# A change to a kernel

A Trainium2 kernel in raw Bass. Each change is traced through the code before it is run; then its result is given, and at the end why.

## The inputs

From the reference program:

~~~python
D_MODEL = 1024
BATCH = 1
SEQ = 512
DEPTH = 1
HEAD_DIM = 64
N_HEADS_A = 8
N_KV_A = 2
GROUP_A = N_HEADS_A // N_KV_A
N_HEADS_B = 8
WINDOW = 128
WIN_BLOCK = 128
T5_BUCKETS = 32
T5_MAX_DIST = 128
GRID_W = 64
NA_ROWS = 8
NA_COLS = 16
PEER_HEADS = 8
PEER_KEYS = 128
N_EXPERTS = PEER_KEYS * PEER_KEYS
PEER_QDIM = 256
PEER_HALF = PEER_QDIM // 2
PEER_TOPK = 16
PEER_CHUNK = 128
EPS = 1e-6
NEG = -1e30
W_QA = N_HEADS_A * HEAD_DIM
W_KVA = N_KV_A * HEAD_DIM
W_B = N_HEADS_B * HEAD_DIM
D_MIX = W_QA + W_B
D_IN = W_QA + 2 * W_KVA + 3 * W_B
IN_SPLITS = [W_QA, W_QA + W_KVA, W_QA + 2 * W_KVA, W_QA + 2 * W_KVA + W_B, W_QA + 2 * W_KVA + 2 * W_B]
A_Q_HEADS = 8
A_KV_HEADS = 2
A_GROUP = A_Q_HEADS // A_KV_HEADS
B_HEADS = 4
B_V_DIM = 2 * HEAD_DIM
A_Q = A_Q_HEADS * HEAD_DIM
A_KV = A_KV_HEADS * HEAD_DIM
B_QK = B_HEADS * 2 * HEAD_DIM
B_V = B_HEADS * B_V_DIM
MIX_WIDTH = A_Q + B_V
IN_WIDTH = A_Q + 2 * A_KV + 2 * B_QK + B_V
D_FF = 4 * D_MODEL
ROPE_THETA = 10000.0
def setup_inputs(seed=0):
    out = dict(first_inputs(seed))
    for name, value in second_inputs(seed + 1).items():
        if name != "x":
            out[name + "_2"] = value
    return out
def setup_inputs(seed=0):
    import zlib
    import numpy as np
    out = dict(_drawn_inputs(seed))
    spreads = {}
    factors = {'norm1_g': 4.501,
     'sink_a': 8.0,
     'out_norm_a': 4.168,
     'out_norm_b': 4.125,
     'a_q_norm_g_2': 8.0,
     'a_k_norm_g_2': 8.0,
     'b_q_norm_g_2': 5.29,
     'b_k_norm_g_2': 7.051,
     'lambda_q1_2': 5.926,
     'lambda_k1_2': 4.593,
     'lambda_q2_2': 4.564,
     'lambda_k2_2': 8.0}
    for name, (base, spread) in spreads.items():
        noise = np.random.default_rng([zlib.crc32(name.encode()), seed]).standard_normal(out[name].shape)
        drawn = base * np.exp(spread * noise) if base else spread * noise
        out[name] = __import__('jax').numpy.asarray(drawn.astype(out[name].dtype))
    for name, factor in factors.items():
        out[name] = (out[name] * factor).astype(out[name].dtype)
    return out
~~~

## The kernel

This version passes the check below. Parts that the changes do not touch are left out, as marked.

~~~python
from contextlib import ExitStack
import numpy as np
import concourse.bass as bass
from concourse import mybir
F32 = mybir.dt.float32
U32 = mybir.dt.uint32
BF16 = mybir.dt.bfloat16
F32R = mybir.dt.float32r
ALU = mybir.AluOpType
ACT = mybir.ActivationFunctionType
AX = mybir.AxisListType
D = 1024
S = 512
NT = 4
KB = 256
EPS = 1e-6
NEG = -1e30
LOW = -3.0e38
RING = 6
D_FF = 4096
LAMBDA_INIT = 0.8 - 0.6 * 1.0
class Lane:
    def __init__(self, sem, eng, serial=False):
        self.sem = sem
        self.eng = eng
        self.serial = serial
        self.count = 0
        self.waited = {}
    def wait(self, *tokens):
        for token in tokens:
            if token is None:
                continue
            if isinstance(token, list):
                self.wait(*token)
                continue
            sem, value = token
            if self.waited.get(sem.name, 0) < value:
                self.waited[sem.name] = value
                if self.eng is not None:
                    self.eng.wait_ge(sem, value)
    def do(self, fn, *waits, apart=False):
        self.wait(*waits)
        if self.serial and self.count and not apart:
            self.wait((self.sem, self.count))
        self.count += 1
        if self.eng is not None:
            fn(self.eng).then_inc(self.sem, 1)
        return (self.sem, self.count)
    def quiet(self, fn, *waits):
        self.wait(*waits)
        if self.eng is not None:
            fn(self.eng)
class Landing:
    def __init__(self, sem):
        self.sem = sem
        self.count = 0
    def load(self, lane, out, in_, *waits):
        lane.wait(*waits)
        self.count += 16
        if lane.eng is not None:
            lane.eng.dma_start(out, in_).then_inc(self.sem, 16)
        return (self.sem, self.count)
    def gather(self, lane, out, table, idx, *waits):
        lane.wait(*waits)
        self.count += 16
        if lane.eng is not None:
            lane.eng.indirect_dma_start(out, None, table, bass.IndirectOffsetOnAxis(ap=idx, axis=0)).then_inc(self.sem, 16)
        return (self.sem, self.count)
class Bank:
    def __init__(self, t):
        self.t = t
        self.drained = []
        self.held = False
N_DMA_SEMS = 64
PARTS = [(36, 16), (52, 16)] + [(kb, 8) for kb in (68, 76, 84, 92, 100, 108, 116, 124, 164, 172, 180, 188)]
def block_program(nc, a, out):
    with ExitStack() as ctx:
        sems = {n: ctx.enter_context(nc.semaphore(n)) for n in ("pe", "act", "dve", "pool")}
        dma_sems = [ctx.enter_context(nc.semaphore(f"dma{n}")) for n in range(N_DMA_SEMS)]
        parts = {}
        for kb, size in PARTS:
            with nc.sbuf_tensor(f"before{kb}", [128, kb * KB], F32):
                with nc.sbuf_tensor(f"part{kb}", [128, size * KB], F32R) as t:
                    parts[kb] = t[:, :]
        arena_t = ctx.enter_context(nc.sbuf_tensor("arena", [128, 196 * KB], F32))
        smalls_t = ctx.enter_context(nc.sbuf_tensor("smalls", [128, 8 * KB + 128], F32))
        uint_t = ctx.enter_context(nc.sbuf_tensor("uint", [128, 768], U32))
        psum = [ctx.enter_context(nc.psum_tensor(f"bank{n}", [128, 512], F32)) for n in range(8)]
        mem = (sems, dma_sems, arena_t[:, :], parts, smalls_t[:, :], uint_t[:, :], psum)
        block = ctx.enter_context(nc.Block())
        @block.sync
        def _(e):
            plan(a, out, mem, "sp", e)
        @block.scalar
        def _(e):
            plan(a, out, mem, "act", e)
        @block.vector
        def _(e):
            plan(a, out, mem, "dve", e)
        @block.gpsimd
        def _(e):
            plan(a, out, mem, "pool", e)
        @block.tensor
        def _(e):
            plan(a, out, mem, "pe", e)
def plan(a, out, mem, live, eng):
    sems, dma_sems, arena, parts, smalls, uint, psum = mem
    pe = Lane(sems["pe"], eng if live == "pe" else None)
    act = Lane(sems["act"], eng if live == "act" else None, serial=True)
    dve = Lane(sems["dve"], eng if live == "dve" else None, serial=True)
    pool = Lane(sems["pool"], eng if live == "pool" else None)
    sp = Lane(None, eng if live == "sp" else None)
    names = [0]
    def landing():
        names[0] += 1
        return Landing(dma_sems[names[0] - 1])
    def at(kb, words):
        lo = int(kb * KB)
        return arena[:, lo:lo + words]
    banks = [Bank(t) for t in psum]
    turn = [0]
    def bank(among=(2, 3, 4, 5, 6, 7)):
        while True:
            turn[0] += 1
            b = banks[among[turn[0] % len(among)]]
            if not b.held:
                return b
    def hold():
        b = bank()
        b.held = True
        return b
    def release(b, t):
        b.held = False
        b.drained = [t]
    x = at(0, 4096).rearrange("p (i d) -> p i d", i=NT)
    slot = [at(16 + 4 * n, 1024) for n in range(5)]
    w_in = at(36, 18 * 1024).rearrange("p (k n) -> p k n", k=8)
    ada_w = [at(108 + 8 * n, 2048).rearrange("p (k n) -> p k n", k=8) for n in range(8)]
    qz = at(124, 16 * 512).rearrange("p (m z t) -> p m z t", m=8, z=2)
    kT = at(156, 5 * 512).rearrange("p (m t) -> p m t", m=5)
    v1 = at(166, 4 * 640).rearrange("p (i n) -> p i n", i=NT)
    cb = at(176, 1024).rearrange("p (k n) -> p k n", k=8)
    hT = at(180, 4096).rearrange("p (k t) -> p k t", k=8)
    w_out = at(36, 8192).rearrange("p (k n) -> p k n", k=8)
    bias_a = at(68, 8 * 384).rearrange("p (h j) -> p h j", h=8)
    bias_b = [at(80 + 2 * n, 512) for n in range(4)]
    keysT = [at(84, 1024), at(104, 1024)]
    o = at(180, 4096).rearrange("p (i d) -> p i d", i=NT)
    prob = [at(108 + 2 * n, 512) for n in range(4)]
    probT = [at(116 + 2 * n, 512).rearrange("p (k q) -> p k q", k=4) for n in range(3)]
    junk = at(88, 1024)
    tmp = at(92, 1024)
# ... lines 153 to 158 left out
    qryT = [at(80 + 2 * n, 512).rearrange("p (m t) -> p m t", m=4) for n in range(2)]
    ring = [at(kb, 2048) for kb in (36, 44, 52, 60, 88, 96)]
    used = [0]
    def small(words):
        lo = used[0]
        used[0] += words
        assert used[0] <= 8 * KB + 128
        return smalls[:, lo:lo + words]
    ident = small(128)
    eps = small(1)
    one = small(128)
    brow = [at(32 + n, 256) if n < 4 else at(24 + n, 256) for n in range(8)]
    c_col = small(8)
    c_tmp = small(8)
    sink = small(8)
    gain_o = small(8)
    stats = small(64)
    mx = small(64).rearrange("p (i h) -> p i h", i=NT)
    nm = small(64).rearrange("p (i h) -> p i h", i=NT)
    rs = small(64).rearrange("p (i h) -> p i h", i=NT)
    iota = small(16)
    gate_w = [small(128) for _ in range(2)]
# ... lines 181 to 186 left out
    idx = [uint[:, 512:640], uint[:, 640:768]]
    l_const = landing()
    l_x = [landing() for _ in range(NT)]
    l_c = landing()
    t_c = l_c.load(sp, c_col, a["c"])
    t_x = [l_x[i].load(sp, x[:, i, :], a["x"][128 * i:128 * i + 128, :]) for i in range(NT)]
    l_g1 = landing()
    t_g1 = l_g1.load(sp, slot[0], a["norm1_g"].partition_broadcast(128))
    l_const.load(act, ident, a["ident"])
    l_const.load(act, iota, a["iota"].partition_broadcast(128))
    l_const.load(act, sink, a["sink"].partition_broadcast(128))
    t_const = l_const.load(act, gain_o, a["gain_o"])
    t_ones = [dve.do(lambda e: e.memset(one, 1.0)), dve.do(lambda e: e.memset(eps, EPS))]
    t = act.do(lambda e: e.activation(c_tmp, c_col, ACT.Exp, scale=-1.0), t_c)
    t = dve.do(lambda e: e.tensor_scalar(c_tmp, c_tmp, 1.0, None, ALU.add), t, t_c)
    t = dve.do(lambda e: e.reciprocal(c_tmp, c_tmp), t)
    t = dve.do(lambda e: e.tensor_tensor(c_tmp, c_tmp, c_col, ALU.mult), t)
    t_cb = dve.do(lambda e: e.tensor_copy(cb, c_tmp.unsqueeze(2).to_broadcast([128, 8, 128])), t)
    l_ada = [landing() for _ in range(8)]
    l_brow = [landing() for _ in range(8)]
    l_win = [landing() for _ in range(2)]
    ada_read = [None] * 8
    landed = {}
    def ada_place(n):
        return n if n < 8 else n % 2
    def load_ada(n):
        s = ada_place(n)
        cols = slice(256 * n, 256 * n + 256)
        tw = l_ada[s].load(sp, ada_w[s], a["w_ada"][:, cols].rearrange("(k p) n -> p k n", p=128), ada_read[s])
        tb = l_brow[s].load(sp, brow[s][0:1, :], a["b_ada"][:, cols], ada_read[s])
        landed[n] = [tw, tb]
    def ada_matmul(n):
        s = ada_place(n)
        b = bank()
        for k in range(8):
            pe.quiet(lambda e: e.matmul(b.t[:, 0:256], cb[:, k, :], ada_w[s][:, k, :], start=(k == 0), stop=False),
                     t_cb, landed[n], b.drained)
        ada_read[s] = pe.do(lambda e: e.matmul(b.t[:, 0:256], one[0:1, :], brow[s][0:1, :], start=False, stop=True), t_ones)
        return b, ada_read[s]
    ada_sum = [at(34 + n, 256) for n in range(2)]
    sum_read = [None, None]
    summed = {}
    def ada_columns(n):
        s, v = ada_place(n), ada_sum[n % 2]
        t = dve.do(lambda e: e.tensor_scalar(v, ada_w[s][:, 0, :], c_tmp[:, 0:1], None, ALU.mult), landed[n], t_cb, sum_read[n % 2])
        for k in range(1, 8):
            t = dve.do(lambda e: e.scalar_tensor_tensor(v, ada_w[s][:, k, :], c_tmp[:, k:k + 1], v, ALU.mult, ALU.add), t)
        ada_read[s] = summed[n] = dve.do(lambda e: e.tensor_tensor(v[0:1, :], v[0:1, :], brow[s][0:1, :], ALU.add), t)
    def ada_total(n):
        if n < 8:
            return ada_matmul(n)
        b = bank()
        sum_read[n % 2] = pe.do(lambda e: e.matmul(b.t[:, 0:256], one, ada_sum[n % 2], start=True, stop=True),
                                summed[n], t_ones, b.drained)
        return b, sum_read[n % 2]
    def shift_chunk(n, dst, free):
        b, t = ada_total(n)
        b.drained = [act.do(lambda e: e.activation(dst, b.t[:, 0:256], ACT.Copy), t, free)]
        return b.drained[0]
    def scale_chunk(n, gain, free):
        b, t = ada_total(n)
        b.drained = [dve.do(lambda e: e.scalar_tensor_tensor(gain, b.t[:, 0:256], 1.0, gain, ALU.add, ALU.mult), t, free)]
        return b.drained[0]
    H = [slice(0, 512), slice(512, 1024)]
    Q = [slice(256 * n, 256 * n + 256) for n in range(4)]
    for n in range(8):
        load_ada(n)
    win_v = a["w_in"].rearrange("(k p) n -> p k n", p=128)
    t_win = [l_win[n].load(sp, w_in[:, 4 * n:4 * n + 4, :], win_v[:, 4 * n:4 * n + 4, :]) for n in range(2)]
    t_ada = []
    for n in range(8):
        t_ada.append(shift_chunk(n, slot[1][:, Q[n]], None) if n < 4 else scale_chunk(n, slot[0][:, Q[n - 4]], t_g1))
    sum_read[:] = [ada_read[2], ada_read[3]]
    load_ada(8)
    load_ada(9)
    def inverse_rms(ss, width, *waits):
        t = act.do(lambda e: e.activation(ss, ss, ACT.Sqrt, bias=eps, scale=1.0 / width), t_ones, *waits)
        return dve.do(lambda e: e.reciprocal(ss, ss), t)
    def inverse_rms_steps(ss, width, *waits):
        t = act.do(lambda e: e.activation(ss, ss, ACT.Sqrt, bias=eps, scale=1.0 / width), t_ones, *waits)
        yield
        return dve.do(lambda e: e.reciprocal(ss, ss), t)
    def sum_squares(src, scratch, dst, *waits):
        return act.do(lambda e: e.activation(scratch, src, ACT.Square, accum_out=dst), *waits)
    ss1 = stats[:, 0:4]
    for i in range(NT):
        t = sum_squares(x[:, i, :], slot[2], ss1[:, i:i + 1], t_x[i])
    t_r1 = inverse_rms(ss1, D, t)
    def transpose_blocks(src, n, copy_to, waits, lanes):
        done = []
        for f in range(0, n, 4):
            b = bank()
            m = min(4, n - f)
            for q in range(m):
                fn = lambda e, q=q: e.transpose(b.t[:, 128 * q:128 * q + 128], src[:, 128 * (f + q):128 * (f + q) + 128], ident)
                if q < m - 1:
                    pe.quiet(fn, waits, t_const, b.drained)
                else:
                    t = pe.do(fn, waits, t_const, b.drained)
            view = b.t[:, 0:128 * m].rearrange("p (k q) -> p k q", k=m)
            b.drained = [copy_to(f, m, view, t, lanes[(f // 4) % len(lanes)])]
            done += b.drained
        return done
    def copy(lane, dst, src, *waits):
        if lane is act:
            return act.do(lambda e: e.activation(dst, src, ACT.Copy), *waits)
        return dve.do(lambda e: e.tensor_copy(dst, src), *waits)
    def split(hi, lo, src, *waits):
        t = act.do(lambda e: e.activation(hi, src, ACT.Copy), *waits)
        return dve.do(lambda e: e.tensor_tensor(lo, src, hi.bitcast(F32), ALU.subtract), t, *waits)
    def product(out_ap, lhs, rhs, first, last_, waits, tell=False):
        pe.quiet(lambda e: e.matmul(out_ap, lhs[0], rhs[0], start=first, stop=False), waits)
        pe.quiet(lambda e: e.matmul(out_ap, lhs[0], rhs[1], start=False, stop=False))
        fn = lambda e: e.matmul(out_ap, lhs[1], rhs[0], start=False, stop=last_)
        if last_ or tell:
            return pe.do(fn)
        pe.quiet(fn)
    hn = [slot[2], at(172, 1024)]
    t_hn_read = [None, None]
    t_hT = []
    for i in range(NT):
        dst = hn[i % 2]
        t = dve.do(lambda e, i=i, dst=dst: e.scalar_tensor_tensor(dst, x[:, i, :], ss1[:, i:i + 1], slot[0], ALU.mult, ALU.mult),
                   t_r1, t_ada, t_x[i], t_hn_read[i % 2])
        t = dve.do(lambda e, dst=dst: e.tensor_tensor(dst, dst, slot[1], ALU.add), t)
        t_norm1 = t
        tt = transpose_blocks(dst, 8, lambda f, m, view, t, lane, i=i: copy(
            lane, hT[:, f:f + m, 128 * i:128 * i + 128], view, t), [t], [act, dve])
        t_hn_read[i % 2] = (pe.sem, pe.count)
        t_hT += tt
    t_zero = [pool.do(lambda e: e.memset(qz[64:128, :, 0, :], 0.0), ada_read), pool.do(lambda e: e.memset(qz[0:64, :, 1, :], 0.0))]
    l_g2 = landing()
    t_g2 = l_g2.load(sp, slot[0], a["norm2_g"].partition_broadcast(128), t_norm1)
    targets = [(slot[2], t_hn_read), (slot[1], t_norm1), (slot[0], t_g2), (slot[3], None)]
    t_mod = [[], [], [], []]
    rest = list(range(8, 24))
    def begin_ada():
        if rest:
            n = rest[0]
            ada_columns(n)
            if n + 2 < 24:
                load_ada(n + 2)
    def end_ada():
        if rest:
            n = rest.pop(0)
            which = (n - 8) // 4
            dst, free = targets[which]
            fn = scale_chunk if which == 2 else shift_chunk
            t_mod[which].append(fn(n, dst[:, Q[n % 4]], free))
    t_q, t_k = [None] * 8, [None] * 5
    for m in range(13):
        begin_ada()
        b = bank()
        for k in range(8):
            fn = lambda e: e.matmul(b.t[:, :], w_in[:, k, 128 * m:128 * m + 128], hT[:, k, :], start=(k == 0), stop=(k == 7))
            w = [t_win[k // 4], t_hT, b.drained]
            t = pe.do(fn, w) if k == 7 else pe.quiet(fn, w)
        if m < 4 or 5 <= m < 9:
            n = m if m < 4 else m - 1
            act.do(lambda e: e.activation(qz[0:64, n, 0, :], b.t[0:64, :], ACT.Copy, scale=0.125), t, t_zero, ada_read)
            t_q[n] = act.do(lambda e: e.activation(qz[64:128, n, 1, :], b.t[64:128, :], ACT.Copy, scale=0.125))
            b.drained = [t_q[n]]
        else:
            n = 0 if m == 4 else m - 8
            t_k[n] = copy(dve, kT[:, n, :], b.t[:, :], t, t_hn_read, ada_read)
            b.drained = [t_k[n]]
        end_ada()
    for i in range(NT):
        begin_ada()
        b, b2 = bank(), bank()
        for k in range(8):
            lhs = hT[:, k, 128 * i:128 * i + 128]
            pe.quiet(lambda e: e.matmul(b.t[:, :], lhs, w_in[:, k, 1792:2304], start=(k == 0), stop=(k == 7)), b.drained)
            fn = lambda e: e.matmul(b2.t[:, 0:128], lhs, w_in[:, k, 1664:1792], start=(k == 0), stop=(k == 7))
            t = pe.do(fn, b2.drained) if k == 7 else pe.quiet(fn, b2.drained)
        t1 = copy(dve, v1[:, i, 128:640], b.t[:, :], t, t_hn_read, ada_read)
        t2 = copy(dve, v1[:, i, 0:128], b2.t[:, 0:128], t)
        b.drained, b2.drained = [t1], [t2]
        t_v = t2
        end_ada()
    t_proj = (pe.sem, pe.count)
    assert not rest
    t_ada_read = ada_read + sum_read
    t_gate1, t_shift2, t_scale2, t_gate2 = t_mod
    l_wout, l_ba, l_keys = landing(), landing(), landing()
    t_ba = l_ba.load(sp, bias_a, a["bias_a"].rearrange("h p j -> p h j"), t_proj)
    t_wout = l_wout.load(act, w_out, a["w_out"].rearrange("(k p) n -> p k n", p=128), t_proj)
    l_bb = [landing() for _ in range(4)]
    bb_read = [None] * 4
    n_prob, n_probT = 4, 3
# ... lines 377 to 379 left out
    t_o = {}
    units = [(i, g, h) for i in range(NT) for g in (0, 1) for h in range(8)]
    def att_scores(u):
        i, g, h = units[u]
        lo, hi = (max(0, i - 1), min(NT - 1, i + 1)) if g == 0 else (0, NT - 1)
        nk = hi - lo + 1
        if g == 0:
            m, km, par = h % 4, 0, h // 4
            j0 = 128 * (lo - i + 1)
            bias, landed_b = bias_a[:, h, j0:j0 + 128 * nk], t_ba
        else:
            m, km, par = 4 + h // 2, 1 + h // 2, h % 2
            s = h % 4
            landed_b = l_bb[s].load(sp, bias_b[s], a["bias_b"][h, 128 * i:128 * i + 128, :], bb_read[s], t_proj)
            bias = bias_b[s]
        b = bank()
        t = pe.do(lambda e: e.matmul(b.t[:, 0:128 * nk], qz[:, m, par, 128 * i:128 * i + 128],
                                     kT[:, km, 128 * lo:128 * hi + 128], start=True, stop=True),
                  t_q[m], t_k[km], t_zero, b.drained)
        P = prob[u % n_prob][:, 0:128 * nk]
        c = 8 * g + h
        first = sink[:, h:h + 1] if g == 0 else LOW
        t = dve.do(lambda e: e.tensor_tensor_reduce(out=P, in0=b.t[:, 0:128 * nk], in1=bias, scale=1.0, scalar=first,
                                                    op0=ALU.add, op1=ALU.max, accum_out=mx[:, i, c:c + 1]),
                   t, landed_b, t_const, prob_read[u % n_prob])
        b.drained = [t]
# ... lines 406 to 409 left out
    def att_transpose(u, t):
        i, g, h = units[u]
        nk = (min(NT - 1, i + 1) - max(0, i - 1) + 1) if g == 0 else NT
        PT = probT[u % n_probT]
        tt = transpose_blocks(prob[u % n_prob], nk, lambda f, m, view, t, lane: copy(
            lane, PT[:, 0:m, :], view, t, probT_read[u % n_probT]), [t], [act if u % 2 else dve])
        prob_read[u % n_prob] = (pe.sem, pe.count)
        return tt
    def att_values(u, t):
        i, g, h = units[u]
        lo, hi = (max(0, i - 1), min(NT - 1, i + 1)) if g == 0 else (0, NT - 1)
        nk = hi - lo + 1
        if h == 0:
            acc_o[g] = banks[g]
        b = acc_o[g]
        c0 = 64 * (h // 4) if g == 0 else 128 + 64 * h
        PT = probT[u % n_probT]
        for q in range(nk):
            fn = lambda e, q=q: e.matmul(b.t[:, 64 * h:64 * h + 64], PT[:, q, :], v1[:, lo + q, c0:c0 + 64],
                                         start=(q == 0), stop=(q == nk - 1))
            w = [t, t_v, b.drained]
            tt = pe.do(fn, w) if q == nk - 1 else pe.quiet(fn, w)
        probT_read[u % n_probT] = tt
        if h == 7:
            cs = slice(8 * g, 8 * g + 8)
            if g == 0:
                te = dve.do(lambda e: e.tensor_tensor(nm[:, i, cs], sink, nm[:, i, cs], ALU.add), prob_done[u])
# ... lines 437 to 440 left out
            te = dve.do(lambda e: e.reciprocal(rs[:, i, cs], rs[:, i, cs]), te)
            r = rs[:, i, cs].unsqueeze(2).to_broadcast([128, 8, 64])
            te = dve.do(lambda e: e.tensor_tensor(o[:, i, 512 * g:512 * g + 512].rearrange("p (h d) -> p h d", h=8),
                                                  b.t[:, :].rearrange("p (h d) -> p h d", h=8), r, ALU.mult), te, tt, t_proj)
            b.drained = [te]
            t_o[i, g] = te
    ss_o = stats[:, 4:12].rearrange("p (i g) -> p i g", i=NT)
    ss2 = stats[:, 12:16]
    mixT_read = [t_proj, t_proj]
# ... lines 450 to 452 left out
    def sums(i):
        for g in (0, 1):
            t = sum_squares(o[:, i, 512 * g:512 * g + 512], junk[:, 0:512], ss_o[:, i, g:g + 1], t_o[i, g], t_proj)
        return t
    def mix(i, t_ro):
        for g in (0, 1):
            part = o[:, i, 512 * g:512 * g + 512]
            t = act.do(lambda e: e.activation(part, part, ACT.Copy, scale=ss_o[:, i, g:g + 1]), t_ro)
        mT = mixT[i % 2]
        def scaled(f, m, view, t, lane):
            gain = gain_o[:, f:f + m].unsqueeze(2).to_broadcast([128, m, 128])
            return dve.do(lambda e: e.tensor_tensor(mT[:, f:f + m, :], view, gain, ALU.mult), t, mixT_read[i % 2], t_const)
        mixed[i] = transpose_blocks(o[:, i, :], 8, scaled, [t], [dve]), (pe.sem, pe.count)
    def project_out(i):
# ... lines 467 to 488 left out
        yield
    def outputs(tiles, t_ro):
        for i in tiles:
            if i not in mixed:
                mix(i, t_ro)
                yield
            if i + 1 in tiles:
                mix(i + 1, t_ro)
                yield
            yield from project_out(i)
    def inverse_rms_end(steps):
        try:
            next(steps)
        except StopIteration as end:
            return end.value
# ... lines 504 to 526 left out
    for _ in first_out:
# ... lines 528 to 543 left out
        def each(fn):
            for n, head in enumerate(heads):
                t[n] = dve.do(lambda e: fn(e, *head), t[n], apart=n > 0)
# ... lines 547 to 557 left out
        tt = transpose_blocks(h2[:, i, :], 8, lambda f, m, view, t, lane: copy(
            lane, h2T[:, f:f + m, :], view, t, last["h2T"], t_att), [t_h2[i]], [act])
# ... lines 560 to 562 left out
        def best(n, t):
            for h in (2 * n, 2 * n + 1):
                for t_b in top16([(score[:, 256 * h + 128 * half:256 * h + 128 * half + 128], top_v[:, h, half, :],
                                   ti_v[:, h, half, :]) for half in (0, 1)], t):
                    yield
                t = t_b
            t_best.append(t)
# ... lines 570 to 611 left out
        for lo in (0, 4):
# ... lines 613 to 688 left out
        for _ in background:
# ... lines 690 to 694 left out
        t2 = slot[1]
        for half in (0, 1):
            t = dve.do(lambda e, half=half: e.tensor_tensor(t2[:, H[half]], acc[half].t[:, :], slot[3][:, H[half]], ALU.mult), t_acc, t_gate2, last.get("t2"))
# ... lines 698 to 712 left out
        last["t2"] = (pe.sem, pe.count)
        yield
    def chain(*gens):
        for g in gens:
            yield from g
# ... lines 718 to 721 left out
        parts = []
        for lo, hi in ((0, 512), (512, 1024), (1024, 1536), (1536, 1792), (1792, 2304)):
# ... lines 724 to 740 left out
    for n, _ in enumerate(rest_of_0):
# ... lines 742 to 745 left out
    for _ in other_out:
# ... lines 747 to 783 left out
    for _ in after_gather(3, t_acc, last["z"]):
# ... lines 785 to 794 left out
        for lo, hi in ((0, 16), (16, 26)):
# ... lines 796 to 811 left out
        t1 = dve.do(lambda e: e.tensor_tensor(ra, qa, cos, ALU.mult), t, t_projected)
        yield
        for part in range(4):
# ... lines 815 to 819 left out
    def place_heads(i):
        def place(f, m, view, t, lane):
            cols = slice(128 * i, 128 * i + 128)
            if f < 8:
                t1 = act.do(lambda e: e.activation(qz2[0:64, f:f + m, 0, cols], view[0:64], ACT.Copy), t, t_zero2)
                t2 = dve.do(lambda e: e.tensor_copy(qz2[64:128, f:f + m, 1, cols], view[64:128]), t, t_zero2)
                return [t1, t2]
            return copy(lane, kT2[:, f - 8:f - 8 + m, cols], view, t, t_ring)
        t_qk2.extend(transpose_blocks(rqk[i], 13, place, [t_rope[i]], [act, dve]))
    t_raw_free = t_gathered
    behind = chain(*[head_norms(i) for i in range(3)])
    for n, _ in enumerate(project2(3)):
# ... lines 832 to 834 left out
    for _ in behind:
        pass
    for _ in head_norms(3):
# ... lines 838 to 865 left out
    def scores2(u):
        i, g, h = units2[u]
        out_p = []
        for c in ((0,) if g == 0 else (0, 1)):
            s = p_turn[0] % 6
            p_turn[0] += 1
            P = prob[s]
# ... lines 873 to 904 left out
    def transpose2(u, st):
        s, t = st
        PT = probT[u % 3]
        tt = transpose_blocks(prob[s], 4, lambda f, m, view, t, lane: copy(
            lane, PT, view, t, probT_read[u % 3]), [t], [act if u % 2 else dve])
        prob_read[s] = (pe.sem, pe.count)
        return tt
    def values2(u, t, t_exp):
        i, g, h = units2[u]
        b = banks[g]
        wd = 64 if g == 0 else 128
        c0 = 64 * (h // 4) if g == 0 else 128 + 128 * h
        PT = probT[u % 3]
# ... lines 918 to 922 left out
        if g == 0 and h == 7:
            r = rs[:, i, 0:8]
            te = dve.do(lambda e: e.reciprocal(r, r), t_exp)
            te = dve.do(lambda e: e.tensor_tensor(o2[:, i, 0:512].rearrange("p (h d) -> p h d", h=8),
                                                  b.t[:, :].rearrange("p (h d) -> p h d", h=8),
                                                  r.unsqueeze(2).to_broadcast([128, 8, 64]), ALU.mult), te, tt, t_rot)
            b.drained = [te]
            t_o2[i, 0] = te
        if g == 1 and h == 3:
            t_o2[i, 1] = copy(dve, o2[:, i, 512:1024], b.t[:, :], tt, t_rot)
            b.drained = [t_o2[i, 1]]
    ss_b = stats[:, 26:42].rearrange("p (i h) -> p i h", i=NT)
    ss3 = stats[:, 42:46]
    sqb = at(100.5, 512)
    mix_read = [t_proj2, t_proj2]
    h3 = {}
    hn = [slot[1], slot[3], slot[4], slot[0]]
    def output2(i):
        ob = o2[:, i, 512:1024].rearrange("p (h d) -> p h d", h=4)
# ... lines 942 to 948 left out
        yield
        t = dve.do(lambda e: e.tensor_tensor(ob, ob, sb.unsqueeze(2).to_broadcast([128, 4, 128]), ALU.mult), t)
        yield
        t = dve.do(lambda e: e.tensor_tensor(ob, ob, subln.unsqueeze(1).to_broadcast([128, 4, 128]), ALU.mult), t, t_b2)
        yield
        mT = mixT2[i % 2]
        tm = transpose_blocks(o2[:, i, :], 8, lambda f, m, view, t, lane: copy(
            lane, mT[:, f:f + m, :], view, t, mix_read[i % 2]), [t, t_o2[i, 0]], [act, dve])
        yield
        for half in (0, 1):
            b = hold()
            for k in range(8):
                fn = lambda e: e.matmul(b.t[:, :], mT[:, k, :], w_out2[:, k, H[half]], start=(k == 0), stop=(k == 7))
                w = [tm, t_wo2, b.drained]
                t = pe.do(fn, w) if k == 7 else pe.quiet(fn, w)
                if k % 2:
                    yield
# ... lines 966 to 971 left out
        t = yield from inverse_rms_steps(ss3[:, i:i + 1], D, t)
        h3[i] = dve.do(lambda e: e.scalar_tensor_tensor(hn[i], x[:, i, :], ss3[:, i:i + 1], slot[2], ALU.mult, ALU.mult), t, t_mg)
        yield
    sdone, tdone = {}, {}
# ... lines 976 to 989 left out
    behind = chain(behind, output2(3))
    l_mlp = [landing() for _ in range(3)]
    l_out = landing()
    mlp_raw = [at(140 + 8 * n, 2048) for n in range(3)]
    mlp_read = [[t_att2, (dve.sem, dve.count), (act.sem, act.count)]] * 3
# ... lines 995 to 1001 left out
    def load_mlp(c):
        if c >= len(plan_mlp):
            return
        kind, half, n = plan_mlp[c]
        if kind == "up":
            dst, src = mlp_raw[c % 3].rearrange("p (k n) -> p k n", k=8), up_v[:, :, 256 * n:256 * n + 256]
        else:
            dst, src = mlp_raw[c % 3].rearrange("p (f n) -> p f n", f=4), down_v[:, 4 * n:4 * n + 4, H[half]]
        mlp_land[c] = l_mlp[c % 3].load(sp, dst, src, mlp_read[c % 3])
    for c in range(3):
        load_mlp(c)
    hT3 = [parts[36 + 16 * n].rearrange("p (k t) -> p k t", k=8) for n in range(2)]
    t_hT3 = []
    w_hi = [parts[68 + 8 * n] for n in range(2)]
    w_lo = [parts[84 + 8 * n] for n in range(2)]
    t_split, part_read = {}, [t_att2] * 2
    def turn3(i):
        cols = slice(128 * i, 128 * i + 128)
        t_hT3.extend(transpose_blocks(hn[i], 8, lambda f, m, view, t, lane: split(
            hT3[0][:, f:f + m, cols], hT3[1][:, f:f + m, cols], view, t, t_att2), [h3[i]], [act]))
    def split_chunk(c):
        t_split[c] = split(w_hi[c % 2], w_lo[c % 2], mlp_raw[c % 3], mlp_land[c], part_read[c % 2], t_rot)
        mlp_read[c % 3] = t_split[c]
        load_mlp(c + 3)
    ready_tiles = [0, 1, 2]
    for n, _ in enumerate(behind):
        if ready_tiles and ready_tiles[0] in h3:
            turn3(ready_tiles.pop(0))
        if n == 8:
            split_chunk(0)
    assert not ready_tiles
    turn3(3)
    t_out2 = (pe.sem, pe.count)
    uT = [[parts[kb + 8 * (f // 4)][:, 512 * (f % 4):512 * (f % 4) + 512] for f in range(16)] for kb in (100, 164)]
    relu = [slot[0][:, 512 * n:512 * n + 512] for n in range(2)]
    square = [slot[1][:, 512 * n:512 * n + 512] for n in range(2)]
    relu_read, square_read = [t_out2] * 2, [t_out2] * 2
    chunk = 0
    for g in (0, 1):
        t_u = [None] * 16
        for c in range(8):
            if chunk < 31:
                split_chunk(chunk + 1)
            wv = [w[chunk % 2].rearrange("p (k n) -> p k n", k=8) for w in (w_hi, w_lo)]
            for q in (0, 1):
                f = 2 * c + q
                b = bank((0, 1, 2, 3) if g == 0 else (4, 5, 6, 7))
                for k in range(8):
                    t = product(b.t[:, :], [w[:, k, 128 * q:128 * q + 128] for w in wv], [h[:, k, :] for h in hT3],
                                k == 0, k == 7, [t_hT3, t_split[chunk], b.drained])
                n = f % 2
                t = act.do(lambda e: e.activation(relu[n], b.t[:, :], ACT.Relu), t, relu_read[n])
                b.drained = [t]
                relu_read[n] = t = dve.do(lambda e: e.tensor_tensor(square[n], relu[n], relu[n], ALU.mult), t, square_read[n])
                t_u[f] = square_read[n] = split(uT[0][f], uT[1][f], square[n], t, t_out2, (pe.sem, pe.count))
            part_read[chunk % 2] = (pe.sem, pe.count)
            chunk += 1
        for half in (0, 1):
            group = banks[4:8] if half == 0 else banks[0:4]
            full = {}
            for c in range(4):
                if chunk < 31:
                    split_chunk(chunk + 1)
                wv = [w[chunk % 2].rearrange("p (f n) -> p f n", f=4) for w in (w_hi, w_lo)]
                for q in range(4):
                    f = 4 * c + q
                    for i in range(NT):
                        full[i] = product(group[i].t[:, :], [u[f][:, 128 * i:128 * i + 128] for u in uT], [w[:, q, :] for w in wv],
                                          f == 0, f == 15, [t_u[f], t_split[chunk], group[i].drained], tell=(q == 3 and i == 3))
                part_read[chunk % 2] = (pe.sem, pe.count)
                chunk += 1
            for i in range(NT):
                b = group[i]
                t = dve.do(lambda e: e.tensor_tensor(x[:, i, H[half]], x[:, i, H[half]], b.t[:, :], ALU.add), full[i])
                b.drained = [t]
                if g == 1:
                    t_end = l_out.load(sp, out[128 * i:128 * i + 128, H[half]], x[:, i, H[half]], t)
    sp.wait(t_end)
def _bucket(rel):
    import math
    n = np.abs(rel)
    big = 8 + (np.log(np.maximum(n, 1).astype(np.float32) / np.float32(8)) / np.float32(math.log(16)) * np.float32(8)).astype(np.int32)
    return np.where(rel > 0, 16, 0) + np.where(n < 8, n, np.minimum(big, 15))
def _rope():
    half = 32
    t = np.arange(S)
    freq = (1.0 / (10000.0 ** (np.arange(0, half, 2, dtype=np.float32) / np.float32(half)))).astype(np.float32)
    ar = (t // 64).astype(np.float32)[:, None] * freq[None, :]
    ac = (t % 64).astype(np.float32)[:, None] * freq[None, :]
    cos = np.concatenate([np.cos(ar), np.cos(ar), np.cos(ac), np.cos(ac)], axis=1)
    sin = np.concatenate([-np.sin(ar), np.sin(ar), -np.sin(ac), np.sin(ac)], axis=1)
    return np.stack([cos, sin], axis=1).astype(np.float32).reshape(4, 128, 2, 64)
_PAIR = [64 * h + d for b in range(4) for h in (b, b + 4) for d in range(64)]
def _layout(i):
# ... lines 1096 to 1100 left out
    r["gain_o"] = np.concatenate([f["out_norm_a"][0], f["out_norm_b"][0]]).reshape(8, 128).T
    qa, ka, va, qb, kb, vb = np.split(np.arange(2304), [512, 640, 768, 1280, 1792])
    r["w_in"] = f["w_in"][0][:, np.concatenate([qa[_PAIR], ka, qb, kb, va, vb])]
    r["w_in_2"] = f["w_in_2"][0][:, np.concatenate([qb, qa[_PAIR], ka, kb, va, vb])]
    r["w_out"], r["w_out_2"] = f["w_out"][0], f["w_out_2"][0]
    r["w_query"] = f["w_query"][0]
# ... lines 1107 to 1126 left out
    r["gain_qk"] = np.concatenate([np.tile(f[n][0], m) for n, m in (
# ... lines 1128 to 1134 left out
def kernel(**inputs):
    import concourse.bacc as _bacc
    from concourse.bass_utils import run_bass_kernel_spmd as _run
    nc = _bacc.Bacc("TRN2", target_bir_lowering=False, num_devices=1)
    arrays = _layout(inputs)
    aps = {n: nc.dram_tensor(f"in_{n}", v.shape, F32, kind="ExternalInput").ap() for n, v in arrays.items()}
    out = nc.dram_tensor("out_y", (S, D), F32, kind="ExternalOutput").ap()
    block_program(nc, aps, out)
    r = _run(nc, [{f"in_{n}": v for n, v in arrays.items()}], core_ids=[0])
    return r.results[0]["out_y"].reshape(1, S, D)
~~~

## The check

Each version is built for the chip and then run in the instruction-level simulator with its race detector on. The run must end, and the outputs must be finite and agree with the reference within bounds. A version can fail by a data race, a semaphore race, a deadlock, NaN or inf, wrong values, a read of memory that it has not written, or a refusal by the build. The simulator fills memory that was never written with NaN and refuses most reads of bytes that still belong to an earlier tile.

## Change 1, to the kernel above

~~~diff
--- before.py
+++ after.py
@@ -72,16 +72,16 @@
         self.drained = []
         self.held = False
 N_DMA_SEMS = 64
-PARTS = [(36, 16), (52, 16)] + [(kb, 8) for kb in (68, 76, 84, 92, 100, 108, 116, 124, 164, 172, 180, 188)]
+PARTS = [(kb, 16) for kb in (36, 52, 92, 180)] + [(kb, 8) for kb in (60, 68, 76, 84, 92, 100, 108, 116, 124, 164, 172, 180, 188)]
 def block_program(nc, a, out):
     with ExitStack() as ctx:
         sems = {n: ctx.enter_context(nc.semaphore(n)) for n in ("pe", "act", "dve", "pool")}
         dma_sems = [ctx.enter_context(nc.semaphore(f"dma{n}")) for n in range(N_DMA_SEMS)]
         parts = {}
         for kb, size in PARTS:
-            with nc.sbuf_tensor(f"before{kb}", [128, kb * KB], F32):
-                with nc.sbuf_tensor(f"part{kb}", [128, size * KB], F32R) as t:
-                    parts[kb] = t[:, :]
+            with nc.sbuf_tensor(f"before{kb}_{size}", [128, kb * KB], F32):
+                with nc.sbuf_tensor(f"part{kb}_{size}", [128, size * KB], F32R) as t:
+                    parts[kb, size] = t[:, :]
         arena_t = ctx.enter_context(nc.sbuf_tensor("arena", [128, 196 * KB], F32))
         smalls_t = ctx.enter_context(nc.sbuf_tensor("smalls", [128, 8 * KB + 128], F32))
         uint_t = ctx.enter_context(nc.sbuf_tensor("uint", [128, 768], U32))
@@ -134,13 +134,12 @@
         b.drained = [t]
     x = at(0, 4096).rearrange("p (i d) -> p i d", i=NT)
     slot = [at(16 + 4 * n, 1024) for n in range(5)]
-    w_in = at(36, 18 * 1024).rearrange("p (k n) -> p k n", k=8)
+    w_raw = [at(36 + 8 * n, 2048) for n in range(3)]
     ada_w = [at(108 + 8 * n, 2048).rearrange("p (k n) -> p k n", k=8) for n in range(8)]
     qz = at(124, 16 * 512).rearrange("p (m z t) -> p m z t", m=8, z=2)
     kT = at(156, 5 * 512).rearrange("p (m t) -> p m t", m=5)
     v1 = at(166, 4 * 640).rearrange("p (i n) -> p i n", i=NT)
-    cb = at(176, 1024).rearrange("p (k n) -> p k n", k=8)
-    hT = at(180, 4096).rearrange("p (k t) -> p k t", k=8)
+    hT = [parts[kb, 16].rearrange("p (k t) -> p k t", k=8) for kb in (92, 180)]
     w_out = at(36, 8192).rearrange("p (k n) -> p k n", k=8)
     bias_a = at(68, 8 * 384).rearrange("p (h j) -> p h j", h=8)
     bias_b = [at(80 + 2 * n, 512) for n in range(4)]
@@ -167,7 +166,7 @@
     ident = small(128)
     eps = small(1)
     one = small(128)
-    brow = [at(32 + n, 256) if n < 4 else at(24 + n, 256) for n in range(8)]
+    brow = [at(176 + n, 256) if n < 4 else at(24 + n, 256) for n in range(8)]
     c_col = small(8)
     c_tmp = small(8)
     sink = small(8)
@@ -200,11 +199,10 @@
     t = act.do(lambda e: e.activation(c_tmp, c_col, ACT.Exp, scale=-1.0), t_c)
     t = dve.do(lambda e: e.tensor_scalar(c_tmp, c_tmp, 1.0, None, ALU.add), t, t_c)
     t = dve.do(lambda e: e.reciprocal(c_tmp, c_tmp), t)
-    t = dve.do(lambda e: e.tensor_tensor(c_tmp, c_tmp, c_col, ALU.mult), t)
-    t_cb = dve.do(lambda e: e.tensor_copy(cb, c_tmp.unsqueeze(2).to_broadcast([128, 8, 128])), t)
+    t_cs = dve.do(lambda e: e.tensor_tensor(c_tmp, c_tmp, c_col, ALU.mult), t)
     l_ada = [landing() for _ in range(8)]
     l_brow = [landing() for _ in range(8)]
-    l_win = [landing() for _ in range(2)]
+    l_win = [landing() for _ in range(3)]
     ada_read = [None] * 8
     landed = {}
     def ada_place(n):
@@ -215,26 +213,16 @@
         tw = l_ada[s].load(sp, ada_w[s], a["w_ada"][:, cols].rearrange("(k p) n -> p k n", p=128), ada_read[s])
         tb = l_brow[s].load(sp, brow[s][0:1, :], a["b_ada"][:, cols], ada_read[s])
         landed[n] = [tw, tb]
-    def ada_matmul(n):
-        s = ada_place(n)
-        b = bank()
-        for k in range(8):
-            pe.quiet(lambda e: e.matmul(b.t[:, 0:256], cb[:, k, :], ada_w[s][:, k, :], start=(k == 0), stop=False),
-                     t_cb, landed[n], b.drained)
-        ada_read[s] = pe.do(lambda e: e.matmul(b.t[:, 0:256], one[0:1, :], brow[s][0:1, :], start=False, stop=True), t_ones)
-        return b, ada_read[s]
-    ada_sum = [at(34 + n, 256) for n in range(2)]
+    ada_sum = [at(32 + n, 256) for n in range(2)]
     sum_read = [None, None]
     summed = {}
     def ada_columns(n):
         s, v = ada_place(n), ada_sum[n % 2]
-        t = dve.do(lambda e: e.tensor_scalar(v, ada_w[s][:, 0, :], c_tmp[:, 0:1], None, ALU.mult), landed[n], t_cb, sum_read[n % 2])
+        t = dve.do(lambda e: e.tensor_scalar(v, ada_w[s][:, 0, :], c_tmp[:, 0:1], None, ALU.mult), landed[n], t_cs, sum_read[n % 2])
         for k in range(1, 8):
             t = dve.do(lambda e: e.scalar_tensor_tensor(v, ada_w[s][:, k, :], c_tmp[:, k:k + 1], v, ALU.mult, ALU.add), t)
         ada_read[s] = summed[n] = dve.do(lambda e: e.tensor_tensor(v[0:1, :], v[0:1, :], brow[s][0:1, :], ALU.add), t)
     def ada_total(n):
-        if n < 8:
-            return ada_matmul(n)
         b = bank()
         sum_read[n % 2] = pe.do(lambda e: e.matmul(b.t[:, 0:256], one, ada_sum[n % 2], start=True, stop=True),
                                 summed[n], t_ones, b.drained)
@@ -252,11 +240,21 @@
     for n in range(8):
         load_ada(n)
     win_v = a["w_in"].rearrange("(k p) n -> p k n", p=128)
-    t_win = [l_win[n].load(sp, w_in[:, 4 * n:4 * n + 4, :], win_v[:, 4 * n:4 * n + 4, :]) for n in range(2)]
+    raw_read = [None] * 3
+    win_land = {}
+    def load_win(c):
+        if c < 9:
+            win_land[c] = l_win[c % 3].load(sp, w_raw[c % 3].rearrange("p (k n) -> p k n", k=8),
+                                            win_v[:, :, 256 * c:256 * c + 256], raw_read[c % 3])
+    for c in range(3):
+        load_win(c)
     t_ada = []
-    for n in range(8):
-        t_ada.append(shift_chunk(n, slot[1][:, Q[n]], None) if n < 4 else scale_chunk(n, slot[0][:, Q[n - 4]], t_g1))
-    sum_read[:] = [ada_read[2], ada_read[3]]
+    for n in range(9):
+        if n < 8:
+            ada_columns(n)
+        if n > 0:
+            t_ada.append(shift_chunk(n - 1, slot[1][:, Q[n - 1]], None) if n < 5 else scale_chunk(n - 1, slot[0][:, Q[n - 5]], t_g1))
+    ada_first = list(ada_read)
     load_ada(8)
     load_ada(9)
     def inverse_rms(ss, width, *waits):
@@ -291,9 +289,9 @@
         if lane is act:
             return act.do(lambda e: e.activation(dst, src, ACT.Copy), *waits)
         return dve.do(lambda e: e.tensor_copy(dst, src), *waits)
-    def split(hi, lo, src, *waits):
+    def split(hi, lo, src, *waits, lane=dve):
         t = act.do(lambda e: e.activation(hi, src, ACT.Copy), *waits)
-        return dve.do(lambda e: e.tensor_tensor(lo, src, hi.bitcast(F32), ALU.subtract), t, *waits)
+        return lane.do(lambda e: e.tensor_tensor(lo, src, hi.bitcast(F32), ALU.subtract), t, *waits)
     def product(out_ap, lhs, rhs, first, last_, waits, tell=False):
         pe.quiet(lambda e: e.matmul(out_ap, lhs[0], rhs[0], start=first, stop=False), waits)
         pe.quiet(lambda e: e.matmul(out_ap, lhs[0], rhs[1], start=False, stop=False))
@@ -310,14 +308,15 @@
                    t_r1, t_ada, t_x[i], t_hn_read[i % 2])
         t = dve.do(lambda e, dst=dst: e.tensor_tensor(dst, dst, slot[1], ALU.add), t)
         t_norm1 = t
-        tt = transpose_blocks(dst, 8, lambda f, m, view, t, lane, i=i: copy(
-            lane, hT[:, f:f + m, 128 * i:128 * i + 128], view, t), [t], [act, dve])
+        cols = slice(128 * i, 128 * i + 128)
+        tt = transpose_blocks(dst, 8, lambda f, m, view, t, lane: split(
+            hT[0][:, f:f + m, cols], hT[1][:, f:f + m, cols], view, t), [t], [act])
         t_hn_read[i % 2] = (pe.sem, pe.count)
         t_hT += tt
-    t_zero = [pool.do(lambda e: e.memset(qz[64:128, :, 0, :], 0.0), ada_read), pool.do(lambda e: e.memset(qz[0:64, :, 1, :], 0.0))]
+    t_zero = [pool.do(lambda e: e.memset(qz[64:128, :, 0, :], 0.0), ada_first), pool.do(lambda e: e.memset(qz[0:64, :, 1, :], 0.0))]
     l_g2 = landing()
     t_g2 = l_g2.load(sp, slot[0], a["norm2_g"].partition_broadcast(128), t_norm1)
-    targets = [(slot[2], t_hn_read), (slot[1], t_norm1), (slot[0], t_g2), (slot[3], None)]
+    targets = [(slot[2], t_hn_read), (slot[1], t_norm1), (slot[0], t_g2), (slot[3], ada_first)]
     t_mod = [[], [], [], []]
     rest = list(range(8, 24))
     def begin_ada():
@@ -334,36 +333,45 @@
             fn = scale_chunk if which == 2 else shift_chunk
             t_mod[which].append(fn(n, dst[:, Q[n % 4]], free))
     t_q, t_k = [None] * 8, [None] * 5
-    for m in range(13):
-        begin_ada()
-        b = bank()
-        for k in range(8):
-            fn = lambda e: e.matmul(b.t[:, :], w_in[:, k, 128 * m:128 * m + 128], hT[:, k, :], start=(k == 0), stop=(k == 7))
-            w = [t_win[k // 4], t_hT, b.drained]
-            t = pe.do(fn, w) if k == 7 else pe.quiet(fn, w)
-        if m < 4 or 5 <= m < 9:
-            n = m if m < 4 else m - 1
-            act.do(lambda e: e.activation(qz[0:64, n, 0, :], b.t[0:64, :], ACT.Copy, scale=0.125), t, t_zero, ada_read)
-            t_q[n] = act.do(lambda e: e.activation(qz[64:128, n, 1, :], b.t[64:128, :], ACT.Copy, scale=0.125))
-            b.drained = [t_q[n]]
-        else:
-            n = 0 if m == 4 else m - 8
-            t_k[n] = copy(dve, kT[:, n, :], b.t[:, :], t, t_hn_read, ada_read)
-            b.drained = [t_k[n]]
-        end_ada()
-    for i in range(NT):
-        begin_ada()
-        b, b2 = bank(), bank()
-        for k in range(8):
-            lhs = hT[:, k, 128 * i:128 * i + 128]
-            pe.quiet(lambda e: e.matmul(b.t[:, :], lhs, w_in[:, k, 1792:2304], start=(k == 0), stop=(k == 7)), b.drained)
-            fn = lambda e: e.matmul(b2.t[:, 0:128], lhs, w_in[:, k, 1664:1792], start=(k == 0), stop=(k == 7))
-            t = pe.do(fn, b2.drained) if k == 7 else pe.quiet(fn, b2.drained)
-        t1 = copy(dve, v1[:, i, 128:640], b.t[:, :], t, t_hn_read, ada_read)
-        t2 = copy(dve, v1[:, i, 0:128], b2.t[:, 0:128], t)
-        b.drained, b2.drained = [t1], [t2]
-        t_v = t2
-        end_ada()
+    w_hi = [parts[60 + 8 * n, 8] for n in range(2)]
+    w_lo = [parts[76 + 8 * n, 8] for n in range(2)]
+    t_win, win_read = {}, [None] * 2
+    def split_win(c):
+        if c < 9:
+            t_win[c] = raw_read[c % 3] = split(w_hi[c % 2], w_lo[c % 2], w_raw[c % 3], win_land[c], win_read[c % 2], lane=pool)
+            load_win(c + 3)
+    split_win(0)
+    for c in range(9):
+        split_win(c + 1)
+        wv = [w[c % 2].rearrange("p (k n) -> p k n", k=8) for w in (w_hi, w_lo)]
+        for m in (2 * c, 2 * c + 1):
+            begin_ada()
+            if m < 13:
+                b = bank()
+                for k in range(8):
+                    t = product(b.t[:, :], [w[:, k, 128 * (m % 2):128 * (m % 2) + 128] for w in wv], [h[:, k, :] for h in hT],
+                                k == 0, k == 7, [t_win[c], t_hT, b.drained])
+                if m < 4 or 5 <= m < 9:
+                    n = m if m < 4 else m - 1
+                    act.do(lambda e: e.activation(qz[0:64, n, 0, :], b.t[0:64, :], ACT.Copy, scale=0.125), t, t_zero, ada_first)
+                    t_q[n] = act.do(lambda e: e.activation(qz[64:128, n, 1, :], b.t[64:128, :], ACT.Copy, scale=0.125))
+                    b.drained = [t_q[n]]
+                else:
+                    n = 0 if m == 4 else m - 8
+                    t_k[n] = copy(dve, kT[:, n, :], b.t[:, :], t, t_hn_read, ada_first)
+                    b.drained = [t_k[n]]
+            else:
+                lo, wd, tiles = (128, 128, range(NT)) if m == 13 else (0, 256, (0, 1) if m % 2 == 0 else (2, 3))
+                dst = 0 if m == 13 else 128 + 256 * (c - 7)
+                for i in tiles:
+                    b = bank()
+                    for k in range(8):
+                        t = product(b.t[:, 0:wd], [h[:, k, 128 * i:128 * i + 128] for h in hT], [w[:, k, lo:lo + wd] for w in wv],
+                                    k == 0, k == 7, [t_win[c], t_hT, b.drained])
+                    t_v = copy(act, v1[:, i, dst:dst + wd], b.t[:, 0:wd], t, t_hn_read, ada_first)
+                    b.drained = [t_v]
+            end_ada()
+        win_read[c % 2] = (pe.sem, pe.count)
     t_proj = (pe.sem, pe.count)
     assert not rest
     t_ada_read = ada_read + sum_read
@@ -1010,10 +1018,10 @@
         mlp_land[c] = l_mlp[c % 3].load(sp, dst, src, mlp_read[c % 3])
     for c in range(3):
         load_mlp(c)
-    hT3 = [parts[36 + 16 * n].rearrange("p (k t) -> p k t", k=8) for n in range(2)]
+    hT3 = [parts[36 + 16 * n, 16].rearrange("p (k t) -> p k t", k=8) for n in range(2)]
     t_hT3 = []
-    w_hi = [parts[68 + 8 * n] for n in range(2)]
-    w_lo = [parts[84 + 8 * n] for n in range(2)]
+    w_hi = [parts[68 + 8 * n, 8] for n in range(2)]
+    w_lo = [parts[84 + 8 * n, 8] for n in range(2)]
     t_split, part_read = {}, [t_att2] * 2
     def turn3(i):
         cols = slice(128 * i, 128 * i + 128)
@@ -1032,7 +1040,7 @@
     assert not ready_tiles
     turn3(3)
     t_out2 = (pe.sem, pe.count)
-    uT = [[parts[kb + 8 * (f // 4)][:, 512 * (f % 4):512 * (f % 4) + 512] for f in range(16)] for kb in (100, 164)]
+    uT = [[parts[kb + 8 * (f // 4), 8][:, 512 * (f % 4):512 * (f % 4) + 512] for f in range(16)] for kb in (100, 164)]
     relu = [slot[0][:, 512 * n:512 * n + 512] for n in range(2)]
     square = [slot[1][:, 512 * n:512 * n + 512] for n in range(2)]
     relu_read, square_read = [t_out2] * 2, [t_out2] * 2
~~~

### Trace

1. Hunks in order.
- `PARTS` and `parts[kb, size]`: adds F32R views of 16 KiB at 92 and 180 and of 8 KiB at 60, all aliasing `arena`.
- `w_in` becomes `w_raw` at 36-44, 44-52, 52-60; `cb` goes; `hT` becomes a hi/lo pair at 92-108 and 180-196.
- `brow[0..3]` moves to 176-180; `brow[4..7]` stays at 28-32.
- `t_cs` replaces `t_cb`; `l_win` has 3 landings.
- `ada_matmul` goes; `ada_sum` moves to 32-34; all chunks use `ada_columns`.
- `load_win` ring; pipelined first ada loop; `ada_first`.
- `split` gains `lane`.
- `hT` is filled by `split` from PSUM; `t_zero` and `slot[3]` wait on `ada_first`.
- The projection loop uses `w_hi` at 60/68, `w_lo` at 76/84, with the low half on `pool`.
- MLP `parts` keys are renamed.

2. Space and overlaps. The largest view ends at 180+16 = 196 KiB, the size of `arena`, as 188+8 already did. Live during projection: `x` 0-16, `slot` 16-36, `w_raw` 36-60, `w_hi`/`w_lo` 60-92, `hT[0]` 92-108, `ada_w` 108-172, `qz` 124-156, `kT` 156-166, `v1` 166-176, `hn[1]` 172-176, `brow[0..3]` 176-180, `hT[1]` 180-196. The new regions are disjoint. One extra landing is drawn from 64; the total depends on lines left out.

3. First ada loop. n=0: `ada_columns(0)` writes `ada_sum[0]`. n=1: columns(1), then `shift_chunk(0)` sets `sum_read[0]`. n=2: columns(2) waits `sum_read[0]` before rewriting. n=8: `scale_chunk(7, slot[0][:, Q[3]])`, since n-5 = 3. The matmul waits `summed[n]`, and `one` times `ada_sum` sums the partitions with the bias added on row 0 only. `load_ada(8)` waits `ada_read[0]`, the last DVE read of `ada_w[0]` and `brow[0]`. In the main loop `ada_columns(8)` waits `sum_read[0]`, set by total(6). Ordered throughout.

4. Does `slot[3]` (28-32) overwrite `brow[4..7]` early? The target now carries `ada_first`, holding the DVE tokens of chunks 4-7. `t_zero` waits the same list before `qz` covers `ada_w[2..5]`; the second memset writes other partitions, after that wait on the same queue. `kT` and `v1` copies wait `ada_first` and `t_hn_read`. Closed by those waits.

5. The `hT` split. ACT copies `view` out of PSUM, and DVE reads the same bank only after token `t` of that copy, so the two engines never share the bank at once. `b.drained` takes the DVE token, which follows the ACT one. `cols` is consumed inside the same trip. `product` waits `t_hT` before reading either half.

6. Weight ring, by hand. `l_win[0]` counts 16, 32, 48 for c = 0, 3, 6. `load_win(c + 3)` follows the assignment of `raw_read[c % 3]`, the pool token, which follows the ACT copy, so each semaphore has one DMA in flight. `split_win(1)` waits `win_read[1] = None`, a first write. At c=1, `split_win(2)` waits `win_read[0]`, the PE count after trip 0; the last product of that trip ends in `pe.do`. The Trainium skill page "TensorE: Matmul & The Clock Gate" states that matmuls finish in program order, so the token covers the quiet ones. At c=8, `split_win(9)` does nothing.

7. Pool lane, not serial. Its tokens are 1 and 2 for the memsets, 3 to 11 for the splits. Can token 4 be met before split 0 ends? Each split touches the same 128 partitions on the same cores, and reuse of `w_lo[c % 2]` is gated by `win_read`, which follows `t_win[c]`. Any pool code in the lines left out takes its tokens from the counter. No stale constant appears.

8. Indices. m=13: c=6, columns 1536+128 = 1664 to 1792, the `va` block, into `v1[:, i, 0:128]`. c=7: columns 1792-2048 into 128-384, tiles (0,1) then (2,3). c=8: into 384-640. m=12: columns 1536-1664, `kT[:, 4]`. 18 trips consume 16 `rest` entries, so `assert not rest` holds. `t_v` is the last copy on serial `act`, covering every earlier `v1` copy. The lambdas run at once, so `b`, `lo`, `dst` bind per trip.

9. Deadlock. SP order at c=0: `load_win(3)`, `load_win(4)`, then `load_ada(10)`; every wait names a token made earlier in the single plan order, so no cycle can form.

10. Later writers of 60-108 and 180-196. `bias_a` (68-80), `w_out` (36-68) and `bias_b` wait `t_proj`. That PE token follows `t_win[8]`, hence all pool and ACT splits, and the last `w_raw` load. `o` at 180 waits `t_proj`; `junk` at 88 likewise. The loads of `keysT` (84, 104), `tmp` (92) and `mixT` are partly left out; `keysT[1]` at 104-108 lay in 90-108, free before and now `hT[0]`. Its wait is not printed.

11. Legality of the new operands. `lane=pool` makes GpSimd run `tensor_tensor(lo, src, hi.bitcast(F32), ALU.subtract)` with `lo` of type F32R. All operands are in SBUF, so the PSUM ban is respected. Whether GpSimd may write float32r, the Trainium skill does not say. On values: if the ACT copy rounds, hi plus lo restores the operand and only lo·lo is dropped. For m≥13 the F32R stationary operand has 128 columns and the moving one 128 or 256, even counts within one bank, with `start` on the first matmul of each bank.

12. Aliasing by name. The views at 60-92, 92-108 and 180-196 are now written under `part` names early, then under `arena` later. Each read in the printed lines follows a write under its own name: `w_hi`/`w_lo` by `split_win`, `hT` by `split`, `bias_a`, `w_out`, `o` by their own loads or writes. The accumulating reads of `rs` and `x` lie outside. A partial rewrite in the omitted lines, such as a constant once parked in 90-108, cannot be excluded from the printed text. The names `w_hi`, `cols`, `dst`, `lo`, `c`, `m` are reassigned at plan level; `hT` as a list would matter only for an omitted use after projection, where `o` has replaced it.

13. Weighing. No printed line yields a certain fault. The riskiest new access is the pool write of `w_lo[c % 2]` while PE reads the previous chunk, closed by `win_read[c % 2] = (pe.sem, pe.count)` and by `t_win[c]` in the product waits. The open risks, in order met, are a build refusal of the F32R output on GpSimd, then an unprinted load into 92-108. The forecast is a pass.

Verdict before the run: it passes the check (chance of passing: 66 in 100).

### Result

The version failed with a data race.

~~~text
RaceCondition: Serialization hazard (Pool instruction with Q7 core 0 writing SBUF partitions 64-79 then Pool instruction with Q7 core 4 writing SBUF partitions 64-79): the earlier instruction is Pool instruction #5 and engine Pool is only synchronized with Pool instructions through #4 when the current instruction issues; two Q7 cores both reading, or both writing, the same 16 SBUF partitions at the same time can corrupt data and hang the Pool engine (seen on trn2 hardware). Make the Pool engine wait for the earlier instruction's completion before it issues the current one.
Earlier instruction:
I-10714 :  PL Memset wait:S[dve]>=79 out=[dt.float32@arena_set+3243008:[[50176, 64], [1024, 8], [1, 512]]] mode=Const constant=0  update:S[pool]++1
Current instruction:
I-10718 :  PL TensorTensor wait:S[dma23]>=16 out=[dt.float32r@part76_8_set:[[2048, 128], [1, 2048]]] in=[dt.float32@arena_set+9216:[[50176, 128], [1, 2048]], dt.float32@part60_8_set:[[2048, 128], [1, 2048]]] op=AluOpType.subtract  update:S[pool]++1
~~~

## Trying a fix

Pool instruction #5 (I-10714) is a memset on 64 partitions that waits for `S[dve]>=79`: the first of the two in `t_zero`, over `qz[64:128, :, 0, :]`. The Q7 cores are counted from the operand's start partition, so its core 0 writes partitions 64-79. I-10718 is the first low half from `split_win(0)`, the subtract into `part76_8`; it starts at partition 0, so its core 4 writes 64-79. It waits for its raw load (`dma23`), the ACT copy and `win_read[0]`, which is None. None of these follows the memset, and Pool is synchronized only through #4. The line that sets it off is `lane=pool` in `split_win`, given that the Pool lane has no `serial=True`. A repair can make Pool wait for its own earlier compute. Doing this in the lane, rather than at split 0 only, also orders the 128-partition splits before any later Pool lane operation that starts at partition 64.

~~~diff
--- before.py
+++ after.py
@@ -109,5 +109,5 @@
     act = Lane(sems["act"], eng if live == "act" else None, serial=True)
     dve = Lane(sems["dve"], eng if live == "dve" else None, serial=True)
-    pool = Lane(sems["pool"], eng if live == "pool" else None)
+    pool = Lane(sems["pool"], eng if live == "pool" else None, serial=True)
     sp = Lane(None, eng if live == "sp" else None)
     names = [0]
~~~

With `serial=True`, split 0 waits for the Pool count 2, which needs both memsets, and each later split waits for the one before. The added waits name only increments already issued on Pool, so they close no cycle, and no token number changes. SBUF use stays the same. What remains open is a second fault hidden behind the first: a left-out writer into the moved regions, or values from the float32r halves that Pool writes. Chance of passing: 82 in 100.

The patched version passed the check.

The run confirms that ordering Pool on its own count closes the reported pair, and that it hid no second fault that the check reports; the patched version was not run on a chip. The patch cures the fault but adds more order than needed: the second memset now waits for the first, whose partitions it does not share, and each split for the one before. Its benefit for later Pool operations starting at partition 64 was not tested alone.

## Why change 1 failed

The bytes are disjoint, `qz` at 124-156 KiB against `w_lo[0]` at 76-84 KiB. The deciding rule comes from the message: two Q7 cores must not write the same 16 partitions at once. The Trainium skill page "GPSIMD Engine Reference" says consecutive Pool instructions are no barrier between cores. Before the change the two memsets, which cover disjoint partitions, were the only Pool lane compute in the printed lines; any later Pool work is left out. Harm on a chip rests on the message's report for trn2.

The trace in hindsight. Step 7 noted "Pool lane, not serial" and answered its own question with "Each split touches the same 128 partitions on the same cores". It compared splits only with splits. It listed the memsets as tokens 1 and 2 but never asked what orders them before the first split. In the printed code `t_zero` is first waited on after `split_win(0)`. A memset starting at partition 64, followed unordered by a 128-partition write, was the pair to test.

Step 10 calls 90-108 "free before", and step 12 speaks of a constant "once parked in 90-108". The first is false: `w_in = at(36, 18 * 1024)` is 72 KiB and covered 36-108. The open risk of steps 11 and 13, a refusal of the F32R output on GpSimd, did not occur: the build accepted it, and the patched version keeps it. Step 13's "No printed line yields a certain fault" is false as well: the unordered memset and first split stand in the printed lines, and the access it ranked riskiest, the reuse of `w_lo[c % 2]`, was not the one that failed.

To carry over. When a change adds a compute instruction to a GpSimd queue that does not wait on its own semaphore, check each Pool compute instruction before or after it whose partition range starts elsewhere but overlaps the new one. Disjoint bytes do not close the case; look for a wait that orders the later of the two after the earlier one's completion.
